# A change to a kernel

A Trainium2 kernel in raw Bass. Each change is traced through the code before it is run; then its result is given, and at the end why.

## The inputs

From the reference program:

~~~python
D_MODEL = 1024
BATCH = 1
SEQ = 512
DEPTH = 2
N_BRANCHES = 4
BRANCH_WIDTH = D_MODEL // 4
HEAD_DIM = 64
N_HEADS = BRANCH_WIDTH // HEAD_DIM
HGRN_CHUNK = 64
IDX_HEADS = 8
IDX_DIM = 32
TOPK_MAX = 256
Q_BLOCK = 128
ROPE_THETA = 10000.0
RWKV_W_LORA = 32
RWKV_A_LORA = 32
RWKV_V_LORA = 32
RWKV_G_LORA = 64
RWKV_COLS = 3 * BRANCH_WIDTH + RWKV_W_LORA + RWKV_A_LORA + RWKV_G_LORA
D_FF = 4 * D_MODEL
NORM_EPS = 1e-6
RWKV_GN_EPS = 64e-5
MASK_VALUE = -1e30
COL_SIZES = (
    BRANCH_WIDTH, BRANCH_WIDTH, BRANCH_WIDTH, BRANCH_WIDTH,
    BRANCH_WIDTH, BRANCH_WIDTH, BRANCH_WIDTH,
    IDX_HEADS * IDX_DIM, IDX_DIM, IDX_HEADS,
    RWKV_COLS,
    BRANCH_WIDTH, BRANCH_WIDTH, BRANCH_WIDTH, N_HEADS,
    N_BRANCHES * D_MODEL,
)
IN_COLS = sum(COL_SIZES)
kernel_name = 'hybrid_gated_hgrn2_dsa_rwkv7_fox'
F32 = jnp.float32
_drawn_inputs = setup_inputs
def setup_inputs(seed: int = 0) -> dict:
    key = jax.random.key(seed)
    ks = jax.random.split(key, 32)
    W = BRANCH_WIDTH
    def nrm(k, shape, scale):
        return scale * jax.random.normal(k, shape, F32)
    def gain(k, n):
        return 1.0 + nrm(k, (DEPTH, n), 0.02)
    return {
        'x': nrm(ks[0], (BATCH, SEQ, D_MODEL), 1.0),
        'norm_mix_pre': gain(ks[1], D_MODEL),
        'norm_mix_post': gain(ks[2], D_MODEL),
        'norm_mlp_pre': gain(ks[3], D_MODEL),
        'norm_mlp_post': gain(ks[4], D_MODEL),
        'w_in': nrm(ks[5], (DEPTH, D_MODEL, IN_COLS), D_MODEL ** -0.5),
        'w_branch': nrm(ks[6], (DEPTH, N_BRANCHES, W, D_MODEL), W ** -0.5),
        'w_out': nrm(ks[7], (DEPTH, D_MODEL, D_MODEL), D_MODEL ** -0.5),
        'hgrn_lb_logits': nrm(ks[8], (DEPTH, W), 1.0),
        'hgrn_norm_w': gain(ks[9], HEAD_DIM),
        'fox_f_bias': 2.0 + nrm(ks[10], (DEPTH, N_HEADS), 0.5),
        'rwkv_mu': jax.random.uniform(ks[11], (DEPTH, RWKV_COLS), F32),
        'rwkv_w0': -3.0 + nrm(ks[12], (DEPTH, W), 1.0),
        'rwkv_w2': nrm(ks[13], (DEPTH, RWKV_W_LORA, W), 0.5 * RWKV_W_LORA ** -0.5),
        'rwkv_a0': nrm(ks[14], (DEPTH, W), 0.5),
        'rwkv_a2': nrm(ks[15], (DEPTH, RWKV_A_LORA, W), RWKV_A_LORA ** -0.5),
        'rwkv_g2': nrm(ks[16], (DEPTH, RWKV_G_LORA, W), RWKV_G_LORA ** -0.5),
        'rwkv_k_k': 0.85 + nrm(ks[17], (DEPTH, W), 0.05),
        'rwkv_k_a': 1.0 + nrm(ks[18], (DEPTH, W), 0.05),
        'rwkv_r_k': nrm(ks[19], (DEPTH, N_HEADS, HEAD_DIM), 0.1),
        'rwkv_ln_w': gain(ks[20], W),
        'rwkv_ln_b': nrm(ks[21], (DEPTH, W), 0.02),
        'rwkv_v0': nrm(ks[22], (DEPTH - 1, W), 0.5),
        'rwkv_v1': nrm(ks[23], (DEPTH - 1, W, RWKV_V_LORA), W ** -0.5),
        'rwkv_v2': nrm(ks[24], (DEPTH - 1, RWKV_V_LORA, W), RWKV_V_LORA ** -0.5),
        'w_up': nrm(ks[25], (DEPTH, D_MODEL, D_FF), D_MODEL ** -0.5),
        'w_down': nrm(ks[26], (DEPTH, D_FF, D_MODEL), D_FF ** -0.5),
    }
def setup_inputs(seed=0):
    import zlib
    import numpy as np
    out = dict(_drawn_inputs(seed))
    spreads = {}
    factors = {'norm_mlp_pre': 2.72,
     'norm_mlp_post': 2.907,
     'hgrn_norm_w': 13.517,
     'rwkv_ln_w': 19.107,
     'rwkv_ln_b': 18.539,
     'norm_mix_post': 2.749,
     'fox_f_bias': 5.521,
     'rwkv_r_k': 4.058}
    for name, (base, spread) in spreads.items():
        noise = np.random.default_rng([zlib.crc32(name.encode()), seed]).standard_normal(out[name].shape)
        drawn = base * np.exp(spread * noise) if base else spread * noise
        out[name] = jnp.asarray(drawn.astype(out[name].dtype))
    for name, factor in factors.items():
        out[name] = (out[name] * factor).astype(out[name].dtype)
    return out
~~~

## The kernel

This version passes the check below. Parts that the changes do not touch are left out, as marked.

~~~python
import numpy as np
import concourse.bass as bass
from concourse import mybir
from contextlib import ExitStack
LAYERS, T, D = 2, 512, 1024
P = 128
KT = D // P
W = D // 4
HD = 64
H = W // HD
NT = T // P
FT = W // P
IH, IDIM, TOPK = 8, 32, min(256, T // 4)
# ... lines 14 to 19 left out
SLOTS, AHEAD = 4, 3
# ... lines 21 to 30 left out
UNIT = {name: (kind, "dve" if name in RAW[:3] else "act") for name, kind, _ in PROJ_A + PROJ_B + PROJ_C + PROJ_D}
UNIT.update({f"gate{n}": ("fm", "act") for n in range(4)}, out=("fm", "act"))
UNIT.update({f"branch{n}": ("br", "dve") for n in range(4)})
ORDER = [(name, 0, n) for name, _, n in PROJ_A + PROJ_B + PROJ_C]
ORDER += [("gate0", 0, 4), ("branch0", 0, 4), ("gate0", 4, 8), ("branch0", 4, 8), ("gate1", 0, 4)]
ORDER += [("branch1", 0, 4), ("gate1", 4, 8), ("branch1", 4, 8), ("dq", 0, 2), ("dk", 0, 2), ("gate2", 0, 3)]
ORDER += [("dv", 0, 2), ("gate2", 3, 4), ("branch2", 0, 4), ("gate2", 4, 8), ("branch2", 4, 8), ("gate3", 0, 4)]
ORDER += [("branch3", 0, 4), ("gate3", 4, 8), ("branch3", 4, 8), ("out", 0, KT)]
DENSE = [(name, i) + UNIT[name] for name, i0, i1 in ORDER for i in range(i0, i1)]
MLP0 = len(DENSE)
BANK0 = -MLP0 % 4
INDEX = {(n, i): k for k, (n, i, _, _) in enumerate(DENSE)}
# ... lines 43 to 45 left out
CHUNK_OF, FIRST_OF = [], []
for k, (name, i, kind, _) in enumerate(DENSE):
    if kind == "br" and i % 4:
        CHUNK_OF.append(CHUNK_OF[-1])
    else:
        CHUNK_OF.append(len(FIRST_OF))
# ... lines 52 to 56 left out
FREED_BY = [max(k for k in range(MLP0) if CHUNK_OF[k] == c) + (DENSE[FIRST_OF[c]][2:] == ("tm", "act") and DENSE[FIRST_OF[c]][1] == 0)
            for c in range(MLP_CHUNK0)] + list(range(MLP0, UNITS))
SKIPPED = (INDEX[("bq", 0)], INDEX[("bk", 0)])
assert (CHUNKS + len(SKIPPED)) % SLOTS == 0 and (MLP_CHUNK0 + len(SKIPPED)) % SLOTS == 0
SLOT = [(c + sum(CHUNK_OF[k] <= c for k in SKIPPED)) % SLOTS for c in range(CHUNKS + AHEAD + 1)]
LOADS = [SLOT[:CHUNKS].count(i) for i in range(SLOTS)]
LOADED = [SLOT[:c + 1].count(SLOT[c]) for c in range(CHUNKS)] + [LOADS[i] + 1 for i in range(AHEAD + 1)]
assert all(SLOT[CHUNK_OF[INDEX[(n, 0)]]] < SLOTS - 1 for n in ("ai", "bv", "dv"))
BEFORE = [max((b for b in range(c) if SLOT[b] == SLOT[c]), default=None) for c in range(CHUNKS)]
END, _n = [], 0
for _, _, kind, _ in DENSE:
    _n += FT if kind == "br" else KT
    END.append(_n)
def schedule():
    reach, taken, gated = {}, {}, {}
    at = 0
    def place(key, steps, limit):
        nonlocal at
        at = max(at, min(at + steps, END[INDEX[limit]]))
        reach[key], taken[key], gated[key] = at, at - TAKE_LAG, at - GATE_LAG
    def all_of(key, last):
        nonlocal at
        end = END[INDEX[last]]
        at = max(at, end)
        reach[key], taken[key], gated[key] = at, max(end, at - TAKE_LAG), max(end, at - GATE_LAG)
    all_of("A0", ("aq", 1))
    all_of("A", ("ag", 1))
    for lv in range(8):
        place(("a_level", lv), FILL["a_level"][lv], ("cl", 0))
    for c in range(NT + 1):
        place(("a_keys", c), FILL["a_keys"], ("cl", 0))
    for c in range(NT):
        place(("a_chunk", c), FILL["a_chunk"], ("cl", 0))
    for i in range(2):
        place(("a_norm", i), FILL["a_norm"], ("cl", 0))
    all_of("B", ("bv", 1))
    for r in range(7):
        place(("b_rope", r), FILL["b_rope"][r], ("branch0", KT - 1))
# ... lines 95 to 101 stand in the diff
        for n in range(2):
            place(("b_att", i, n), FILL["b_att"][n][i % 2], ("gate1", 3))
            taken[("b_att", i, n)] = held
    all_of("C", ("gate1", 3))
    place("c_start", FILL["c_start"], ("gate2", 2))
    for i in range(2):
        place(("c_prep", i), FILL["c_prep"][i], ("gate2", 2))
    for c in range(NT):
        for n in range(2):
            place(("c_mask", c, n), FILL["c_mask"], ("gate2", 2))
        for lv in range(1, 7):
            for n in range(2):
                place(("c_level", c, lv, n), FILL["c_level"][n], ("gate2", 2))
        for i in range(3):
            place(("c_out", c, i), FILL["c_out"][i], ("gate2", 2))
    for i in range(2):
        place(("c_norm", i), FILL["c_norm"], ("dv", 1))
    all_of("D", ("gate2", 3))
    for i in range(2):
        place(("d_prep", i), FILL["d_prep"], ("gate3", 3))
    taken[("d_prep", 1)] = at
    held = at
    for i in range(16):
        for n in range(2):
            place(("d_att", i, n), FILL["d_att"][n], ("gate3", 3))
# ... lines 127 to 131 left out
FILL = {"a_level": (8, 8, 8, 8, 8, 8, 8, 8), "a_keys": 2, "a_chunk": 2, "a_norm": 4, "b_rope": (8, 4, 4, 3, 3, 3, 3), "b_ix": 1, "b_topk": (5, 6),
# ... lines 133 to 144 left out
for name, n in (("ones", P), ("eps", 1), ("ident", P), ("blk", P), ("roth", P), ("roti", P), ("rep", P), ("reprot", P),
# ... lines 146 to 151 left out
def constants():
# ... lines 153 to 155 left out
    put("ident", (i == j) * 1.0)
# ... lines 157 to 190 left out
    def at(self, layer, k):
        return self.handle, layer * self.per_layer + k
    def up(self, times=1):
        self.count += times
        return self.handle, 1
def trunk_kernel(nc, x_in, wproj, wmerge, wrest, par_in, con_in, mask_in, rope_in, out):
# ... lines 197 to 201 left out
    with ctx:
# ... lines 203 to 205 left out
        def signal(name, per_layer):
            signals.append(Signal(ctx.enter_context(nc.semaphore(name)), name, per_layer))
            return signals[-1]
# ... lines 209 to 242 left out
        def C(name, lo=0, hi=P, n=P):
            return con[lo:hi, CC[name]:CC[name] + n]
# ... lines 245 to 248 left out
        def heads(ap):
            return ap.rearrange("p (h t) -> p h t", h=H)
        def over_heads(ap):
            return ap[:, None, :].to_broadcast([P, H, P])
# ... lines 253 to 260 left out
        def level(side, k):
            m = (side * len(LEVELS) + k) * P
            return over_heads(msk[:, m:m + P])
        def half(i):
            return slab[:, i // 2, (i % 2) * T:(i % 2 + 1) * T]
        c_halves = [half(i) for i in (24, 25, 26, 27, 28, 29, 31, 18, 19)]
        c_pairs = [slab[:, 12, :], slab[:, 13, :]]
        lora = par[:, NPAR:NPAR + 256]
        v1w = par[:, NPAR + 256:NPAR + 320].rearrange("p (t n) -> p t n", t=FT)
        v2w = par[0:32, NPAR + 320:NPAR + 576]
        once = ctx.enter_context(nc.semaphore("tables_loaded"))
        ones_loaded = ctx.enter_context(nc.semaphore("ones_loaded"))
        par_first = ctx.enter_context(nc.semaphore("params_first_loaded"))
        masks_loaded = ctx.enter_context(nc.semaphore("masks_loaded"))
        x_loaded = [ctx.enter_context(nc.semaphore(f"x_loaded_{i}")) for i in range(4)]
        masks_ready = ctx.enter_context(nc.semaphore("masks_ready"))
        cleared = ctx.enter_context(nc.semaphore("buffers_cleared"))
        carrier = ctx.enter_context(nc.semaphore("wait_carrier"))
        stored = ctx.enter_context(nc.semaphore("out_stored"))
        rope_in_ = signal("rope_loaded", 16)
        w_arrived = [ctx.enter_context(nc.semaphore(f"weights_arrived_{s}")) for s in range(SLOTS)]
        par_loaded = signal("params_loaded", 32)
        x_tiles = signal("x_updated", 2 * KT)
        dense_done = signal("dense_done", UNITS)
        w_hi_done = signal("weights_hi_ready", CHUNKS)
        w_split = signal("weights_split", CHUNKS)
        act_took = signal("act_took_dense", ACT0)
# ... lines 288 to 294 stand in the diff
        added = signal("squares_added", 2 * (KT - 2))
        xsummed = signal("x_squares_added", KT - 1)
        v_ready = signal("eps_term_ready", 1)
        rstd_done = signal("rstd_by_exp", 3)
        rstd_tr = signal("rstd_transposed", 1)
        rstd_col = signal("rstd_column_ready", 1)
        h_hi = signal("h_hi_ready", 2 * KT)
        h_ready = signal("h_ready", 2 * KT)
        h_raw = signal("h_normalized_raw", KT)
        h_norm_hi = signal("h_normalized_hi", KT)
        h_norm = signal("h_normalized", KT)
        a_prep = signal("a_gate_logit_ready", 1)
        a_ln = signal("a_log_gate_ready", 1)
        a_sig = signal("a_sigmoids_ready", 4)
        a_diff = signal("a_decay_exponents_ready", 7)
        a_exp = signal("a_decays_ready", 7)
        a_ops = signal("a_level_operands_ready", 8)
        a_kd = signal("a_key_exponents_ready", 1)
        a_kde = signal("a_key_decays_ready", 1)
        a_kops = signal("a_chunk_operands_ready", 1)
        a_sc = signal("a_scores_ready", 8 * NT)
        a_sc_used = signal("a_scores_taken", 8 * NT)
        a_tr = signal("a_keys_transposed", 4)
        a_tr_used = signal("a_keys_taken", 4)
# ... lines 319 to 370 left out
        c_m = signal("c_pairwise_ready", 6 * NT)
        c_mu = signal("c_pairwise_masked", 6 * NT)
        c_x1 = signal("c_inverse_started", NT)
# ... lines 374 to 379 left out
        c_u = signal("c_solution_ready", NT)
# ... lines 381 to 400 left out
        def _(sp):
# ... lines 402 to 418 left out
            with sp.Fori(0, LAYERS) as layer:
                def rows(src, per_layer, at, n=1):
                    return src[bass.ds(sp.snap(layer * per_layer + at), n)]
                for c in range(SLOTS, MLP_CHUNK0):
                    name, i, kind, _ = DENSE[FIRST_OF[c]]
                    sp.wait_ge(*dense_done.at(layer, FREED_BY[BEFORE[c]] + 1))
                    if kind == "br":
# ... lines 426 to 446 left out
        def _(pe):
# ... lines 448 to 450 left out
            with pe.Fori(0, LAYERS) as L:
# ... lines 452 to 460 left out
                def begin(d):
                    name, i, kind, _ = DENSE[d]
                    c = CHUNK_OF[d]
                    if kind == "br":
# ... lines 465 to 467 left out
                    if kind == "tm" or d == 0:
                        c += i == 0
                    if d == FIRST_OF[CHUNK_OF[d]]:
# ... lines 471 to 474 left out
                def dense(place_):
                    for s_ in range(step[0], REACH[place_]):
                        d = sum(e <= s_ for e in END)
                        name, i, kind, _ = DENSE[d]
                        k = s_ - (END[d - 1] if d else 0)
                        c = CHUNK_OF[d]
                        src = u if name in RAW or name == "out" else hn
                        if k == 0:
                            begin(d)
                        if name == "bs":
                            pe.wait_ge(*h_norm.at(L, k + 1))
                        o_ = bank(d)
                        if kind == "tm":
                            tt = 2 * i + k // 4
                            pair = SLOT[c - i]
                            for k_ in (2 * (k % 4), 2 * (k % 4) + 1):
                                ins = product3(o_[:, (tt % 2) * W:(tt % 2 + 1) * W].rearrange("p (a n) -> p a n", a=2),
                                               [h[:, k_, tt * P:(tt + 1) * P] for h in src],
                                               [w[:, pair:pair + 2, k_ * P:(k_ + 1) * P] for w in wsp], k_ == 0, k_ == KT - 1)
                        elif kind == "br":
                            ins = product3(o_[:, :], weights(c, i % 4 * FT + k), [v[:, int(name[-1]) % 2, k, :] for v in y],
                                           k == 0, k == FT - 1)
                        else:
                            ins = product3(o_[:, :], weights(c, k), [v[:, k, :] for v in src], k == 0, k == KT - 1)
                        if s_ + 1 == END[d]:
                            ins.then_inc(*dense_done.up())
                    step[0] = REACH[place_]
                def enter():
                    begin(0)
                    begin(1)
                    for k in range(KT):
# ... lines 506 to 511 left out
                        ins = mm(ps[4][:, :], C("ones"), xsq[:, k, :], start=k == 0, stop=k == KT - 1)
                    ins.then_inc(*sumsq.up())
                    step[0] = END[1]
                def norm_total(j, b, first):
                    pe.wait_ge(*added.at(L, (j + 1) // 2 * (KT - 2)))
                    mm(ps[b][:, :], C("ones"), rstd[:, :], start=first, stop=False)
                    pe.wait_ge(*squared.at(L, (j + 1) * KT))
                    mm(ps[b][:, :], C("ones"), tmp[:, (KT - 1) % 4, :], start=False, stop=True).then_inc(*sumsq.up())
                def attention(which, q, k, v, pt):
                    base = 16 * which
                    def logits(p):
# ... lines 523 to 533 left out
                        if not last:
                            for side in range(2):
                                mm(ps[4 + side][:, b * P:n], C("ident"), C("cneg"), start=False, stop=True).then_inc(*at_lg.up())
                    def transposed(i):
# ... lines 538 to 540 left out
                        for j in range(i // H + 1):
                            ins = pe.transpose(ps[6][:, j * P:(j + 1) * P], S(6 + i % 4 // 2, i % 2)[:, j * P:(j + 1) * P],
                                               C("ident"))
# ... lines 544 to 558 left out
                    for p in range(8):
                        if p + 1 < 8:
                            logits(p + 1)
                        dense(("bd"[which] + "_att", 2 * p, 0))
                        transposed(2 * p)
                        dense(("bd"[which] + "_att", 2 * p, 1))
                        if p:
                            outputs(p - 1)
                        dense(("bd"[which] + "_att", 2 * p + 1, 0))
                        transposed(2 * p + 1)
                        dense(("bd"[which] + "_att", 2 * p + 1, 1))
# ... lines 570 to 582 left out
                dense("A0")
                pe.wait_ge(once, ONCE)
                pe.wait_ge(*rstd_done.at(L, 1))
                for tt in range(NT):
                    ins = pe.transpose(ps[7][:, tt * P:(tt + 1) * P], rstd[:, tt * P:(tt + 1) * P], C("ident"))
                ins.then_inc(*rstd_tr.up())
                dense("A")
                pe.wait_ge(*rstd_col.at(L, 1))
                E, k_ = S(5), S(1)
                for lv in range(8):
                    dense(("a_level", lv))
# ... lines 594 to 611 left out
                dense(("a_keys", 0))
                pe.wait_ge(*a_kops.at(L, 1))
                for c in range(NT):
# ... lines 615 to 618 left out
                    for t in range(FT):
                        ins = pe.transpose(ps[4][:, t * P:(t + 1) * P], S(19)[:, t, c * P:(c + 1) * P], C("ident"))
                    ins.then_inc(*a_tr.up())
                    dense(("a_keys", c + 1))
# ... lines 623 to 625 left out
                pe.wait_ge(*act_took.at(L, TAKEN_BY["act"][INDEX[("ai", 1)]]))
                for c in range(NT):
# ... lines 628 to 645 left out
                    dense(("a_chunk", c))
                dense(("a_norm", 0))
                pe.wait_ge(*a_sq.at(L, 2))
                for t in range(FT):
                    mm(ps[4 + t][:, :], C("blk"), S(19, t), start=True, stop=True).then_inc(*a_ss.up())
                dense(("a_norm", 1))
                dense("B")
                pe.wait_ge(*a_var.at(L, 1))
                pe.wait_ge(*act_took.at(L, TAKEN_BY["act"][INDEX[("bs", 0)]]))
                for tt in range(NT):
                    ins = pe.transpose(ps[7][:, tt * P:(tt + 1) * P], small[:, tt * P:(tt + 1) * P], C("ident"))
                ins.then_inc(*b_iwt.up())
                for r, (src, t, con_name) in enumerate(((8, 0, "roth"), (8, 1, "roth"), (9, 0, "roth"), (9, 1, "roth"),
                                                        (11, 0, "roti"), (11, 1, "roti"))):
                    if r >= 2:
                        pe.wait_ge(*b_rope.at(L, r - 1))
                    mm(ps[4 + r % 2][:, :], C(con_name), S(src, t), start=True, stop=True).then_inc(*b_rot.up())
                    dense(("b_rope", r))
                mm(ps[6][:, :], C("rep", 0, IDIM), small[0:IDIM, :], start=True, stop=True).then_inc(*b_rep.up())
                pe.wait_ge(*b_rope.at(L, 5))
                mm(ps[4][:, :], C("reprot", 0, IDIM), small[0:IDIM, :], start=True, stop=True).then_inc(*b_rot.up())
                dense(("b_rope", 6))
                pe.wait_ge(*b_rope.at(L, 7))
                pe.wait_ge(*b_iwc.at(L, 1))
                n_ix = 0
                for b in range(1, NT):
                    for t in range(2):
                        if n_ix:
                            pe.wait_ge(*b_relu.at(L, n_ix))
                        for j in range(4):
                            lo = j * IDIM
                            mm(ps[4 + j][:, 0:(b + 1) * P], S(11)[lo:lo + IDIM, t, b * P:(b + 1) * P],
                               S(0, 1)[lo:lo + IDIM, 0:(b + 1) * P], start=True, stop=True).then_inc(*b_ix.up())
                        n_ix += 4
                        dense(("b_ix", n_ix - 1))
                pe.wait_ge(*b_relu.at(L, n_ix))
                dense(("b_topk", TOPK // 8 - 1))
# ... lines 683 to 688 stand in the diff
                pe.wait_ge(*c_mix.at(L, 2))
# ... lines 690 to 696 stand in the diff
                pe.wait_ge(*c_vhc.at(L, 1))
                for t in range(FT):
                    mm(ps[6 + t][:, :], v2w[:, t * P:(t + 1) * P], S(11, 0)[0:32, :], start=True, stop=True)\
                        .then_inc(*c_vg.up())
                pe.wait_ge(*c_sg.at(L, 4))
                for t in range(FT):
                    pe.wait_ge(*c_sq.at(L, t + 1))
                    mm(ps[4 + t][:, :], C("blk"), S(5, t), start=True, stop=True).then_inc(*c_ss.up())
                dense(("c_prep", 0))
                for t in range(FT):
                    pe.wait_ge(*c_vgs.at(L, 2))
                    pe.wait_ge(*c_bsq.at(L, 1 + t))
                    mm(ps[6 + t][:, :], C("blk"), S(0, t), start=True, stop=True).then_inc(*c_ss.up())
                dense(("c_prep", 1))
                pe.wait_ge(*c_til.at(L, 1))
                n_tr = 0
                for src in (8, 5, 14):
                    for half in range(2):
                        if n_tr >= 4:
                            pe.wait_ge(*c_tru.at(L, n_tr - 3))
                        for cc in range(2):
                            for t in range(FT):
                                ins = pe.transpose(ps[4 + n_tr % 4][:, cc * 256 + t * P:cc * 256 + (t + 1) * P],
                                                   S(src)[:, t, (2 * half + cc) * P:(2 * half + cc + 1) * P], C("ident"))
# ... lines 721 to 725 left out
                LTm, MTm, RBm, RKm, X_, XT_, R_, *PPs = c_halves
                for c in range(NT):
                    cs = slice(c * P, (c + 1) * P)
                    for i, ops in ((0, ((BB, AA), (KK, AA))), (2, ((BB, RT), (KK, RT))), (4, ((AA, BB),))):
# ... lines 730 to 732 left out
                        if i >= 4:
                            dense(("c_mask", c, 0))
                            pe.wait_ge(*c_mu.at(L, 6 * c + 2))
                        for m, (a_, b_) in enumerate(ops):
                            for t in range(FT):
                                for side in range(2):
# ... lines 739 to 741 left out
                                    if m == len(ops) - 1 and t == FT - 1:
                                        ins.then_inc(*c_m.up())
                    dense(("c_mask", c, 1))
                    pe.wait_ge(*c_mu.at(L, 6 * c + 6))
                    pe.wait_ge(*c_x1.at(L, c + 1))
                    for lv in range(1, 7):
# ... lines 748 to 763 left out
                        level_product(ps[4], LTm, X_, 0).then_inc(*c_pp.up())
                        dense(("c_level", c, lv, 0))
# ... lines 766 to 768 left out
                        if lv < 6:
                            level_product(ps[5], XT_, PP, 0).then_inc(*c_xx.up())
                        level_product(ps[6], PP, XT_, 1).then_inc(*c_xx.up())
                        dense(("c_level", c, lv, 1))
# ... lines 773 to 783 left out
                    dense(("c_out", c, 0))
                    pe.wait_ge(*c_bu.at(L, c + 1))
                    pe.wait_ge(*c_xxu.at(L, 11 * c + 11))
                    for h in range(H):
                        hs = slice(h * HD, (h + 1) * HD)
                        ins = mm(ps[5][:, hs], XT_[:, h * P:(h + 1) * P], R_[:, hs], start=True, stop=True)
                    ins.then_inc(*c_u.up())
                    dense(("c_out", c, 1))
# ... lines 792 to 814 left out
                    dense(("c_out", c, 2))
                pe.wait_ge(*c_yu.at(L, NT))
                pe.wait_ge(*c_st.at(L, NT + 1))
                for t in range(FT):
                    mm(ps[4 + t][:, :], C("blk"), S(3, t), start=True, stop=True).then_inc(*c_mean.up())
                dense(("c_norm", 0))
                for t in range(FT):
# ... lines 822 to 824 left out
                    mm(ps[6 + t][:, :], C("blk"), S(5, t), start=True, stop=True).then_inc(*c_var.up())
                dense(("c_norm", 1))
# ... lines 827 to 830 left out
                dense("D")
                pe.wait_ge(*y_ready.at(L, 2))
                dense(("d_prep", 0))
# ... lines 834 to 837 left out
                dense(("d_prep", 1))
                pe.wait_ge(*d_bcu.at(L, H))
                pe.wait_ge(*act_took.at(L, TAKEN_BY["act"][INDEX[("dv", 1)]]))
                attention(1, S(10), S(11), slab[:, 12, :].rearrange("p (c n) -> p c n", c=NT), 8)
                dense("branches")
                outs = INDEX[("out", 0)]
                begin(outs)
                begin(outs + 1)
                for k in range(KT):
                    pe.wait_ge(*m_split.at(L, k + 1))
                    for d in (outs, outs + 1):
                        ins = product3(bank(d)[:, :], weights(CHUNK_OF[d], k), [v[:, k, :] for v in u], k == 0, k == KT - 1)
# ... lines 850 to 852 left out
                dense("rest")
# ... lines 854 to 877 left out
                def eps_term(j):
                    if j == 10:
                        pe.wait_ge(*xsummed.at(L, KT - 1))
                        mm(ps[4][:, :], C("ones"), xsq[:, 0, :], start=True, stop=True).then_inc(*sumsq.up())
                    if j == 12:
                        pe.wait_ge(*v_ready.at(L, 1))
                        mm(ps[5][:, :], C("ones"), xsq[:, 1, :], start=True, stop=False)
# ... lines 885 to 889 left out
        def _(act):
            fn = act.activation
            def link(ins, sig=act_step):
                ins.then_inc(*sig.up())
                act.wait_ge(*sig.at(L, sig.count))
# ... lines 895 to 908 left out
            with act.Fori(0, LAYERS) as L:
# ... lines 910 to 934 left out
                place = [0]
                def gate_free(n, m):
                    g = n * 2 + m // 4 - 1
                    if g >= 0:
# ... lines 939 to 941 left out
                        else:
                            act.wait_ge(*product.at(L, TAKEN_BY["dve"][INDEX[("branch0", m_)]]))
# ... lines 944 to 946 left out
                def take_steps(steps, split_steps=0):
                    while place[0] < MLP0 and END[place[0]] <= steps:
                        d = place[0]
                        name, i, kind, by = DENSE[d]
                        c = CHUNK_OF[d]
# ... lines 952 to 971 left out
                        place[0] += 1
                        split_to(place[0])
                    while split_at[0] < MLP0 and END[split_at[0]] <= split_steps:
                        split_to(split_at[0] + 1)
                def split_to(last):
                    for d in range(split_at[0], last):
                        c = CHUNK_OF[d]
                        if c and (d == FIRST_OF[c] if DENSE[d][2] == "br" else d + 1 == MLP0 or CHUNK_OF[d + 1] > c):
                            hi_part(c + AHEAD)
                    split_at[0] = max(split_at[0], last)
# ... lines 982 to 1020 left out
                def attn_out(which, b):
                    act.wait_ge(*at_pv.at(L, which * NT + b + 1))
                    if b == 0 and which:
                        act.wait_ge(*dense_done.at(L, INDEX[("branch1", KT - 1)] + 1))
                    fn(y[0][:, 1, :, b * P:(b + 1) * P], ps[7][:, b % 2 * 256:b % 2 * 256 + 256].rearrange("p (t n) -> p t n", t=FT),
                       ACT.Copy).then_inc(*y_hi.up())
                hi_part(AHEAD)
# ... lines 1028 to 1032 left out
                norm_rstd(1, bias=C("eps", n=1))
                act.wait_ge(*lb_in.at(L, 1))
                fn(col[:, 7, 0:4], col[:, 6, 0:4], ACT.Exp).then_inc(*lb_exp.up())
                take_steps(END[INDEX[("aq", 0)]])
# ... lines 1037 to 1042 left out
                for m in range(4):
                    norm_hi(m)
                    if m == 1:
                        split_to(INDEX[("ag", 0)] + 1)
                take_steps(END[INDEX[("ag", 0)]])
                for m in range(4, KT):
                    norm_hi(m)
                take_steps(END[INDEX[("ag", 1)]])
# ... lines 1051 to 1103 left out
                take(("b_topk", TOPK // 8 - 1))
# ... lines 1105 to 1108 left out
                    t = i_ % FT
                    fn(S(2 + i_ // FT, t), ps[b][:, :], ACT.Sigmoid, bias=pcol("w0" if i_ < FT else "a0", t)).then_inc(*c_sg.up())
                for i_ in range(3):
                    lora_taken(i_, 4 + i_)
                lora_taken(3, 4)
                act.wait_ge(*c_vh.at(L, 1))
                fn(S(11, 0)[0:32, :], ps[5][0:32, :], ACT.Copy).then_inc(*c_vhc.up())
                for t in range(FT):
                    fn(S(5, t), S(13, t), ACT.Square, scale=pcol("kk", t)).then_inc(*c_sq.up())
                for t in range(FT):
                    act.wait_ge(*c_vg.at(L, t + 1))
                    fn(S(6, t), ps[6 + t][:, :], ACT.Sigmoid, bias=pcol("v0", t)).then_inc(*c_vgs.up())
                take("C")
                for t in range(FT):
                    fn(S(4, t), S(13, t), ACT.Copy, scale=pcol("kk", t))
                act.wait_ge(*c_sg.at(L, 4))
                for t in range(FT):
                    ins = fn(S(0, t), S(3, t), ACT.Identity, scale=pcol("ka", t), bias=col[:, 5, 6 + t:7 + t])
                ins.then_inc(*c_kf.up())
                act.preload_act_table(ACT.Ln)
                act.wait_ge(*c_ex.at(L, 1))
                fade = float(np.exp(-0.5))
                fn(slab[:, 6, :], slab[:, 1, :], ACT.Exp, scale=-fade)
# ... lines 1132 to 1138 stand in the diff
                fn(v1st[:, :, :].rearrange("p t n -> p (t n)"), slab[:, 14, :], ACT.Copy)
                take("c_start")
                take(("c_prep", 0))
                take(("c_prep", 1))
                tmf = [slab[:, i, :] for i in (1, 2, 4)]
                for n_tr in range(6):
                    act.wait_ge(*c_tr.at(L, n_tr + 1))
                    fn(tmf[n_tr // 2][:, (n_tr % 2) * T:(n_tr % 2 + 1) * T], ps[4 + n_tr % 4][:, :], ACT.Copy)\
                        .then_inc(*c_tru.up())
                X_, XT_, R_ = c_halves[4:7]
                for c in range(NT):
                    take(("c_mask", c, 1))
                    for k_ in range(11):
                        act.wait_ge(*c_xx.at(L, 11 * c + k_ + 1))
                        n = LEVELS[k_ // 2 + 1]
                        tgt, bk, side = (X_, 5, 0) if k_ % 2 == 0 and k_ < 10 else (XT_, 6, 1)
                        if k_ == 10:
                            ins = fn(halves(tgt, n, side), packed(ps[bk][:, 0:256], n), ACT.Copy)
                        else:
                            for r in range(2):
                                rs = slice(r * HD, (r + 1) * HD)
                                into = tgt[rs, :].rearrange("p (h r b two n) -> p h r b two n", r=2, two=2, h=H, n=n)[:, :, r, :, side, :]
                                from_ = ps[bk][rs, 0:256].rearrange("p (h r b n) -> p h r b n", r=2, h=H, n=n)[:, :, r, :, :]
# ... lines 1162 to 1170 left out
                    act.wait_ge(*c_u.at(L, c + 1))
# ... lines 1172 to 1191 left out
                fn(s5, s5, ACT.Ln, bias=C("ones", SM_F, SM_F + H, 1)).then_inc(*d_ln.up())
# ... lines 1193 to 1199 left out
                norm_rstd(2, bias=C("eps", n=1))
# ... lines 1201 to 1208 left out
                def split_ahead(q, j, times):
                    c = MLP_CHUNK0 + (j + AHEAD) % 16
                    s_ = (j + AHEAD) % SLOTS
                    assert SLOT[c] == s_
                    act.wait_ge(w_arrived[s_], L * (16 * LOADS[s_]) + q * 64 + 16 * (LOADED[c] + 4 * ((j + AHEAD) // 16)))
# ... lines 1214 to 1235 left out
        def _(pool):
            pool.memset(v1st[:, :, :], 0.0).then_inc(cleared, 1)
            for c in (1, 2):
                pool.wait_ge(w_hi_done.handle, c + 1)
                if c == 2:
                    pool.wait_ge(w_split.handle, 2)
                pool.tensor_tensor(wlo[:, c, :], wraw[:, c, :], whi[:, c, :].bitcast(f32), SUB).then_inc(w_split.handle, 1)
            with pool.Fori(0, LAYERS) as L:
                def lo_part(c):
                    pool.wait_ge(*w_hi_done.at(L, c + 1))
                    s_ = SLOT[c]
                    for n in range(4):
                        cs = slice(n * W, (n + 1) * W)
                        ins = pool.tensor_tensor(wlo[:, s_, cs], wraw[:, s_, cs], whi[:, s_, cs].bitcast(f32), SUB)
                    ins.then_inc(*w_split.up())
                def add_square(j, m):
                    first = j // 2 * (KT - 2)
                    pool.wait_ge(*squared.at(L, j * KT + m + 1))
                    if m > 1:
                        pool.wait_ge(*added.at(L, first + m - 1))
                    pool.tensor_tensor(rstd[:, :], rstd[:, :], tmp[:, m % 4, :], ADD).then_inc(*added.up())
                first_out = CHUNK_OF[INDEX[("out", 0)]]
                for c in range(AHEAD, MLP_CHUNK0 + AHEAD):
                    if 0 < c - AHEAD - first_out < KT - 1:
                        add_square(1, c - AHEAD - first_out)
# ... lines 1261 to 1267 stand in the diff
                pool.sem_inc(carrier, 1)
                pool.memset(acc[:, :, :], 0.0).then_inc(*acc0.up())
                def lo_ahead(q, j, times):
                    s_ = (j + AHEAD) % SLOTS
                    pool.wait_ge(*w_hi_done.at(L, q * 16 + (MLP_CHUNK0 + j + AHEAD + 1)))
                    for n in range(4):
                        cs = slice(n * W, (n + 1) * W)
                        ins = pool.tensor_tensor(wlo[:, s_, cs], wraw[:, s_, cs], whi[:, s_, cs].bitcast(f32), SUB)
                    ins.then_inc(*w_split.up(times))
                with pool.Fori(0, QUARTERS - 1) as q:
                    for j in range(16):
                        lo_ahead(q, j, QUARTERS - 1)
                for j in range(16):
                    lo_ahead(QUARTERS - 1, j, 1)
                    if j < KT - 1:
                        if j:
                            pool.wait_ge(*xsummed.at(L, j))
                        pool.tensor_tensor(xsq[:, 0, :], xsq[:, 0, :], xsq[:, j + 1, :], ADD).then_inc(*xsummed.up())
                    if j >= 10:
                        add_square(3, j - 9)
        @block.vector
        def _(dve):
            tt, ts, stt = dve.tensor_tensor, dve.tensor_scalar, dve.scalar_tensor_tensor
            def link(ins, sig=dve_step):
                ins.then_inc(*sig.up())
                dve.wait_ge(*sig.at(L, sig.count))
# ... lines 1294 to 1310 left out
            with dve.Fori(0, LAYERS) as L:
                def carry_wait():
                    dve.sem_inc(carrier, 1)
# ... lines 1314 to 1320 left out
                def residual_enter(j, src, gain, part, split_gain, first):
                    dve.wait_ge(*rstd_done.at(L, j))
                    base = dve_step.count
                    def add(m):
                        dve.wait_ge(*dve_step.at(L, base + m + 1))
# ... lines 1326 to 1330 left out
                    for m in range(KT + 2):
                        if m < KT:
                            stt(src[:, m, :], src[:, m, :], pcol(gain, m), rstd[:, :], MUL, MUL).then_inc(*dve_step.up())
# ... lines 1334 to 1340 left out
                place = [0]
                def gated(place_):
                    gated_to(GATED_TO[place_])
                def gated_to(steps):
                    while place[0] < MLP0 and END[place[0]] <= steps:
                        d = place[0]
                        name, m, kind, _ = DENSE[d]
                        if kind == "br":
                            n, g_ = int(name[-1]), tmp[:, m % 4, :]
                            dve.wait_ge(*dense_done.at(L, d + 1))
                            dve.wait_ge(*act_took.at(L, TAKEN_BY["act"][INDEX[(f"gate{n}", m)]]))
# ... lines 1352 to 1354 left out
                        place[0] += 1
# ... lines 1356 to 1360 left out
                def taken_raw(name, i):
                    d = INDEX[(name, i)]
# ... lines 1363 to 1394 left out
                for m in range(KT):
# ... lines 1396 to 1398 left out
                    if m == 3:
                        taken_raw("ag", 0)
                        dve.wait_ge(*a_ln.at(L, 1))
                        for t in range(FT):
                            carry_wait()
# ... lines 1404 to 1425 left out
                for lv in range(8):
                    for c in range(NT):
                        dve.wait_ge(*a_sc.at(L, lv * NT + c + 1))
                        if lv == 0:
                            tt(heads(AT[c]), heads(ps[4 + c][:, :]), over_heads(C("ident")), MUL).then_inc(*a_sc_used.up())
                        else:
                            carry_wait()
                            n_ = LEVELS[lv - 1]
                            dve.copy_predicated(halves(AT[c], n_, 1).rearrange("p (h b) n -> p h b n", h=H),
# ... lines 1435 to 1462 left out
                dve.wait_ge(*act_took.at(L, TAKEN_BY["act"][INDEX[("bv", 1)]]))
# ... lines 1464 to 1482 left out
                for b in range(1, NT):
# ... lines 1484 to 1495 left out
                    link(tt(sc[:, b * P:n], sc[:, b * P:n], C("cneg"), ADD))
                for r in range(TOPK // 8):
                    for b in range(1, NT):
                        n = (b + 1) * P
                        sc = scores(b)
                        carry_wait()
                        ins = dve.max(col[:, b, :], sc)
                    link(ins)
                    gated_to(GATED_TO[("b_topk", r)] - 2)
                    carry_wait()
# ... lines 1506 to 1510 left out
                    gated(("b_topk", r))
# ... lines 1512 to 1524 left out
                def softmax(which, bias, between=()):
# ... lines 1526 to 1537 left out
                    def masked(i):
# ... lines 1539 to 1544 left out
                        carry_wait()
# ... lines 1546 to 1563 left out
                dve.wait_ge(*act_took.at(L, TAKEN_BY["act"][INDEX[("cl", 0)]]))
                softmax(0, lambda b, h, n: C("cneg") if b == 0 else scores(b), ((3, 15, 1), (2, 14, 2), (1, 13, 2), (0, 12, 2)))
                dve.wait_ge(*c_sg.at(L, 2))
                for t in range(FT):
                    carry_wait()
# ... lines 1569 to 1582 left out
                link(tt(slab[:, 7, :], v1st[:, :, :].rearrange("p t n -> p (t n)"), slab[:, 14, :], SUB))
                link(stt(slab[:, 7, :], slab[:, 6, :], pcol("flag"), slab[:, 7, :], MUL, MUL))
                link(tt(slab[:, 14, :], slab[:, 14, :], slab[:, 7, :], ADD), c_ex)
                dve.wait_ge(*c_ss.at(L, 2))
                for t in range(FT):
                    ins = ts(S(5, t), ps[4 + t][:, :], 1e-24, None, ALU.max)
                ins.then_inc(*c_kkv.up())
                dve.wait_ge(*c_kf.at(L, 1))
                link(tt(slab[:, 13, :], slab[:, 13, :], slab[:, 0, :], MUL))
                for t in range(FT):
                    stt(S(0, t), S(12, t), pcol("rk", t), S(13, t), MUL, MUL).then_inc(*c_bsq.up())
                gated(("c_prep", 0))
                dve.wait_ge(*c_exd.at(L, 1))
                tt(slab[:, 6, :], slab[:, 6, :], slab[:, 12, :], MUL)
                dve.wait_ge(*c_kkr.at(L, 1))
                link(tt(slab[:, 4, :], slab[:, 4, :], slab[:, 5, :], MUL))
                link(tt(slab[:, 3, :], slab[:, 3, :], slab[:, 4, :], MUL))
                stt(slab[:, 7, :], slab[:, 7, :], -1.0, slab[:, 4, :], MUL, MUL)
                link(tt(slab[:, 5, :], slab[:, 8, :], slab[:, 3, :], MUL))
                dve.wait_ge(*c_ss.at(L, 4))
                for t in range(FT):
                    tt(S(0, t), ps[6 + t][:, :], S(14, t), MUL)
                link(tt(slab[:, 8, :], slab[:, 8, :], slab[:, 13, :], MUL), c_til)
                link(dve.memset(st[:, :, :], 0.0), c_st)
# ... lines 1607 to 1620 stand in the diff
                            pair = c_pairs[i // 2].rearrange("p (m t two n) -> p m t two n", m=2, two=2, n=P)
                            mask = C("slt" if i < 2 else "sle")[:, None, None, :].to_broadcast([P, 2, FT, P])
                            ins = tt(pair[:, :, :, i % 2, :], ps[4 + i][:, :].rearrange("p (m t n) -> p m t n", m=2, n=P),
                                     mask, MUL)
                        else:
                            carry_wait()
                            m0 = len(LEVELS) * P
# ... lines 1628 to 1636 stand in the diff
                        n = LEVELS[lv]
                        dve.copy_predicated(halves(PPs[lv % 2], n, 0).rearrange("p (h b) n -> p h b n", h=H),
                                            level_half(1, lv, n, 0), packed(ps[4][:, 0:256], n)
                                            .rearrange("p (h b) n -> p h b n", h=H)).then_inc(*c_ppu.up())
# ... lines 1641 to 1646 stand in the diff
                    link(ins)
                    for t in range(FT):
                        ins = ts(st[:, t, :], st[:, t, :], col[:, 3, t * NT + c:t * NT + c + 1], None, MUL)
                    link(ins, c_st)
                    gated(("c_out", c, 2))
                dve.wait_ge(*c_mean.at(L, 2))
                for t in range(FT):
                    ins = stt(S(3, t), ps[4 + t][:, :], -1.0 / HD, S(3, t), MUL, ADD)
                link(ins, c_cen)
                dve.wait_ge(*c_var.at(L, 2))
                for t in range(FT):
                    ins = ts(S(5, t), ps[6 + t][:, :], 1.0 / HD, GN_EPS, MUL, ADD)
                ins.then_inc(*c_vv.up())
                dve.wait_ge(*c_rr.at(L, 1))
                link(tt(slab[:, 3, :], slab[:, 3, :], slab[:, 5, :], MUL))
                for t in range(FT):
                    ins = ts(S(3, t), S(3, t), pcol("lnw", t), pcol("lnb", t), MUL, ADD)
                link(ins)
                link(tt(slab[:, 3, :], slab[:, 3, :], slab[:, 0, :], ADD))
                dve.wait_ge(*c_g.at(L, 2))
                for t in range(FT):
                    ins = tt(S(3, t), ps[4 + t][:, :], S(3, t), MUL)
                link(ins)
                gated("D")
                dve.wait_ge(*dense_done.at(L, INDEX[("branch0", KT - 1)] + 1))
# ... lines 1672 to 1676 left out
                gated_to(END[INDEX[("branch2", 1)]])
                dve.wait_ge(*d_ln.at(L, 1))
                link(tt(t5, t5, f_, SUB))
                carry_wait()
                dve.tensor_tensor_scan(c5, C("ones", SM_F, SM_F + H, P)[:, 0:1].to_broadcast([H, T]), t5, 0.0, MUL, ADD)\
# ... lines 1682 to 1691 left out
                carry_wait()
# ... lines 1693 to 1770 left out
def kernel(**inputs):
# ... lines 1772 to 1780 left out
    args = [nc.dram_tensor(k, v.shape, mybir.dt.from_np(v.dtype), kind="ExternalInput").ap() for k, v in arrays.items()]
    args.append(nc.dram_tensor("out", (P, KT * T), mybir.dt.float32, kind="ExternalOutput").ap())
# ... lines 1783 to 1786 left out
~~~

## The check

Each version is built for the chip and then run in the instruction-level simulator with its race detector on. The run must end, and the outputs must be finite and agree with the reference within bounds. A version can fail by a data race, a semaphore race, a deadlock, NaN or inf, wrong values, a read of memory that it has not written, or a refusal by the build. The simulator fills memory that was never written with NaN and refuses most reads of bytes that still belong to an earlier tile.

## Change 1, to the kernel above

~~~diff
--- before.py
+++ after.py
@@ -95,7 +95,7 @@
     for i in range(3 * IH):
         place(("b_ix", i), FILL["b_ix"], ("branch0", KT - 1))
     for r in range(TOPK // 8):
-        place(("b_topk", r), FILL["b_topk"][r // 8] + 4 * (r == TOPK // 8 - 1), ("gate1", 3))
+        place(("b_topk", r), FILL["b_topk"][r // 8] + 2 * (r == TOPK // 8 - 1), ("gate1", 3))
     taken[("b_topk", TOPK // 8 - 1)] = at
     held = at
     for i in range(16):
@@ -288,7 +288,7 @@
         dve_took = signal("dve_took_dense", DVE0 + 16 * QUARTERS)
         relu_done = signal("relu_ready", 8 * QUARTERS)
         hid_hi = signal("hidden_hi_ready", 8 * QUARTERS)
-        dve_step = signal("dve_step", 175)
+        dve_step = signal("dve_step", 171)
         act_step = signal("act_step", 7)
         squared = signal("squared", 4 * KT)
         sumsq = signal("sum_of_squares", 4)
@@ -683,6 +683,7 @@
                 attention(0, S(8), S(9), slab[:, 10, :].rearrange("p (c n) -> p c n", c=NT), 0)
                 pe.wait_ge(*at_pt.at(L, 16))
                 lora_out(2, 6)
+                dense("C")
                 pe.wait_ge(*c_sg.at(L, 1))
                 lora_out(3, 4)
                 pe.wait_ge(*c_sg.at(L, 2))
@@ -690,7 +691,6 @@
                 for t in range(FT):
                     ins = mm(ps[5][0:32, :], v1w[:, t, :], S(14, t), start=t == 0, stop=t == 1)
                 ins.then_inc(*c_vh.up())
-                dense("C")
                 dense("c_start")
                 pe.wait_ge(*at_o.at(L, NT))
                 pe.wait_ge(*c_sg.at(L, 3))
@@ -1132,7 +1132,7 @@
                 fn(slab[:, 8, :], slab[:, 1, :], ACT.Exp, scale=fade)
                 fn(slab[:, 7, :], slab[:, 2, :], ACT.Exp, scale=-fade)
                 fn(col[:, 3, :], col[:, 4, :], ACT.Exp, scale=-fade).then_inc(*c_exd.up())
-                split_to(INDEX[("branch1", 3)] + 1)
+                split_to(INDEX[("gate1", 4)] + 1)
                 act.wait_ge(*c_kkv.at(L, 1))
                 link(fn(slab[:, 5, :], slab[:, 5, :], ACT.Ln))
                 fn(slab[:, 5, :], slab[:, 5, :], ACT.Exp, scale=-0.5).then_inc(*c_kkr.up())
@@ -1261,7 +1261,7 @@
                     lo_part(c)
                     for d in range(MLP0):
                         name, m, kind, _ = DENSE[d]
-                        if kind == "br" and name != "branch0" and CHUNK_OF[d] == c - AHEAD:
+                        if kind == "br" and name != "branch0" and CHUNK_OF[d] == c - AHEAD - ((name, m // 4) == ("branch1", 0)):
                             pool.wait_ge(*product.at(L, TAKEN_BY["dve"][d]))
                             pool.tensor_tensor(acc[:, m, :], acc[:, m, :], tmp[:, m % 4, :], ADD).then_inc(*merged.up())
                 pool.wait_ge(*m_split.at(L, KT))
@@ -1607,14 +1607,13 @@
                 gated(("c_prep", 1))
                 LTm, MTm, RBm, RKm, X_, XT_, R_, *PPs = c_halves
                 dve.wait_ge(*c_tru.at(L, 6))
+                dve.tensor_copy(heads(X_), over_heads(C("ident")))
+                dve.tensor_copy(heads(XT_), over_heads(C("ident")))
                 link(dve.tensor_copy(heads(PPs[1]), over_heads(C("ident"))))
                 for c in range(NT):
                     def by_parity(ap, par):
                         return ap.rearrange("p (t two n) -> p t two n", two=2, n=P)[:, :, par, :]
                     gated(("c_mask", c, 0))
-                    dve.wait_ge(*c_m.at(L, 6 * c + 1))
-                    dve.tensor_copy(heads(X_), over_heads(C("ident")))
-                    link(dve.tensor_copy(heads(XT_), over_heads(C("ident"))))
                     for i in range(6):
                         dve.wait_ge(*c_m.at(L, 6 * c + i + 1))
                         if i < 4:
@@ -1628,9 +1627,10 @@
                             ins = dve.copy_predicated(by_parity(X_, i % 2), msk[:, m0:m0 + P][:, None, :].to_broadcast([P, FT, P]),
                                                       ps[i][:, 0:256].rearrange("p (t n) -> p t n", n=P))
                         ins.then_inc(*c_mu.up())
-                    dve.wait_ge(*c_mu.at(L, 6 * c + 2))
-                    carry_wait()
-                    dve.copy_predicated(heads(XT_), level(0, 0), heads(LTm)).then_inc(*c_x1.up())
+                        if i == 3:
+                            dve.wait_ge(*c_mu.at(L, 6 * c + 2))
+                            carry_wait()
+                            dve.copy_predicated(heads(XT_), level(0, 0), heads(LTm)).then_inc(*c_x1.up())
                     for lv in range(1, 7):
                         dve.wait_ge(*c_pp.at(L, 6 * c + lv))
                         carry_wait()
@@ -1641,6 +1641,10 @@
                         link(dve.tensor_copy(heads(PPs[(lv + 1) % 2]), over_heads(C("ident"))))
                         gated(("c_level", c, lv, 1))
                     gated(("c_out", c, 1))
+                    if c + 1 < NT:
+                        dve.tensor_copy(heads(X_), over_heads(C("ident")))
+                        dve.wait_ge(*c_u.at(L, c + 1))
+                        dve.tensor_copy(heads(XT_), over_heads(C("ident")))
                     dve.wait_ge(*c_s.at(L, c + 1))
                     for t in range(FT):
                         ins = tt(st[:, t, :], st[:, t, :], ps[7][:, t * HD:(t + 1) * HD], ADD)
~~~

### Trace

1. Diff in order.
- `b_topk` last fill: +4 becomes +2. This shifts `at`, `held` and the tables built from them.
- `dve_step` per layer: 175 becomes 171.
- PE: `dense("C")` moves ahead of `wait c_sg 1`, `lora_out(3, 4)`, the `c_sg`/`c_mix` waits and the `v1w` matmuls. Any steps left to it touch banks 0..3 and `dense_done`.
- ACT: `split_to` goes one unit further, from branch1,3 to gate1,4.
- Pool: the merge of branch1,0..3 moves one chunk later. It touches `acc`, `tmp` and `merged`.
- DVE: identity copies into `X_` and `XT_` leave the chunk head. They go before the loop and to the end of chunks 0..2, the `XT_` one behind `c_u`.
- DVE: the `XT_` seeding, which raises `c_x1`, moves to just after i == 3.

2. The `dve_step` count. Each of NT = 4 chunks loses one `link(dve.tensor_copy(heads(XT_), ...))`. The new copies carry no increment, and the existing `link` on `PPs[1]` stays. 175 - 4 = 171. The moved `copy_predicated` still raises `c_x1` once per chunk, 4 in all. Both counts balance.

3. First identities. `X_` is half 28 and `XT_` is half 29, the two halves of slab 14. Are old readers of slab 14 finished? PE transposes `S(14)` last in `for src in (8, 5, 14)`, and ACT raises `c_tru` to 6 only after waiting `c_tr` 6. ACT's copy of slab 14 into `v1st` stands earlier on the same queue. DVE's own read, `tt(S(0, t), ps[6 + t], S(14, t), MUL)`, is followed by links. `dve.wait_ge(*c_tru.at(L, 6))` precedes the new copies, so all three readers are covered. The removed wait, `c_m` 6c+1, is repeated as the first wait of the i loop.

4. Completion before the next use. The Trainium skill's Vector engine page says the DRAIN after each op does not make a same-engine read-after-write safe, and names a semaphore as one cure. For c = 0 the two copies stand before `link(... PPs[1] ...)`, on a strict FIFO queue, and that link waits for a later instruction's completion. For c = 1..3 the copies precede the `st` add and its `link(ins)`, then a second link. The predicated writes of the next chunk come after those links.

5. `X_` refilled at the end of chunk c without waiting for `c_u`: who still uses it? ACT writes `X_` at even `k_` below 10, last at k_ = 8 (level 5). PE last reads it in `level_product(ps[4], LTm, X_, 0)` at lv = 6, which raises `c_pp` to 6c+6. DVE waited for `c_pp` 6c+lv at lv = 6. For c = 0 that is 6, for c = 2 it is 18. The product `mm(ps[5], XT_, R_)` does not name `X_`. ACT's target after `c_u` lies in lines 1172 on and is not printed. No printed line touches `X_` there.

6. `XT_` refilled. Its last writer is ACT at k_ = 10. PE waits `c_xxu` 11c+11, reads `XT_` and raises `c_u`. DVE waits `c_u` c+1 before the copy, so both write and read are ordered. Can this wait hang? PE reaches `c_u` before the work behind `c_s`, on which DVE waited anyway, and `gated(("c_out", c, 1))` keeps its place before both. No new cycle arises. Chunk 3 refills nothing and nothing follows it.

7. Seeding after i == 3. `LTm` is the m = 0 half of `c_pairs[0]`, written at i = 0 and 1. The wait `c_mu` 6c+2 covers both. `XT_` is already identity. PE waits for `c_mu` 6c+6 and `c_x1` c+1 before the levels, and ACT writes `XT_` only after PE's `c_xx`. Banks 4 and 5 for i = 4, 5 are written by PE after `c_mu` 6c+2, so the DVE reads of them are past. The operands are the same as before the move.

8. `dense("C")` earlier. Does it need something ACT or DVE does only after `c_vh`? gate1,3 needs chunk G+3, where G is the chunk of gate1,0. Its high part is started when gate1,0 is split. In the earlier version PE also ran `dense("C")` before the `c_vg` matmuls, while ACT's `take("C")` stood after `wait c_vg`. Between `c_sg` and that wait ACT shows no take or split. So the split must already come early, unless the left-out lines 1105 to 1108 hold it. The banks for gate1,0..3 come from branch0,4..7, freed by DVE products. The GATED_TO values for attention are left out. PE had already passed attention with its fills, near the end of gate1, so most of these banks are needed there already.

9. The fill of +2. topk now sums to 40 + 48 + 2 = 90, and later places are capped by gate1,3. Does gate1,0 stay within `held`? With a phases of 64 + 10 + 8 + 8 = 90 steps, and a stretch ag1..bv1 of probably 11 units = 88, `at` would start 2 past bv1. Then 2 + 28 + 24 + 90 = 144, and with 56 for the c projections that is 88 into the gate0 stretch. END of gate1,0 is 32+8+32+8+8 = 88. The order lists are left out, so this is a plausible fit and no proof. A value of 88 would still take gate1,0.

10. `split_to(gate1,4)`. Call branch1's first chunk X. gate1,4 is X+1, so this adds `hi_part(X+4)`, which uses X's slot. SP loads it only after `dense_done` of branch1,3. ACT therefore may stall until PE ends branch1,3. PE can go through `c_start`, `c_prep` 0 and `c_prep` 1. Its waits there outside `dense` are `at_o`, `c_sg`, `c_vhc`, `c_sq`, `c_vgs` and `c_bsq`, the last from DVE behind `c_kf`, which ACT raised earlier. Only afterwards does PE wait for `c_til`, which needs `c_kkr` from behind the stall. So a hang needs `c_start` plus both `c_prep` fills below 8 steps. These FILL values are left out. The gates of branch1,0..3 are taken by `take("C")` at the latest, before the split, so banks are free.

11. Pool merge. branch1,0..3 now merge at c = X+4, after `lo_part(X+4)`, which waits for `hi_part(X+4)`. ACT's gate1,4 take may wait for `merged`. Would that be circular? ACT issues `hi_part(X+4)` in the explicit split, before `take("c_start")`. The two edits match exactly. branch1,4..7 merge at c = X+8, so `merged` keeps its order, and every unit is still met once because c - AHEAD - 1 stays in range.

12. Weighing. The data orders of the DVE hunk close mostly on printed lines. The riskiest access is the early refill of `X_`, closed by `dve.wait_ge(*c_pp.at(L, 6 * c + lv))` at lv = 6. The remaining risk is a hang through the early `hi_part(X+4)` or the early `dense("C")`, which depends on fills not printed. The paired split and merge edits fit the slot arithmetic. The forecast is a pass, with deadlock as the main alternative.

Verdict before the run: it passes the check (chance of passing: 73 in 100).

### Result

The version passed the check. It also gave the right result on a Trainium2 chip.

## Why change 1 passed

A near version deadlocked:

~~~text
DeadlockException: Deadlock detected!
simulate(): machine quiescent with 13 timeline(s) still parked — deadlock:
  Core 0: DVE waits for an instruction of its own.
  The program has branches, so an instruction said to be still to come may never run.
  Core 0: DVE is stuck at I-13287 (TensorTensor, kernel.py:1373): dve_step (Sem126) is 172 and must be >= 176. DVE I-13281 (TensorTensor, kernel.py:1372) adds 1 on each pass of its loop, and DVE is stuck in that loop at I-13287; 170 more instructions would add to it.
  Core 0: ACT is stuck at I-8727 (Activation, kernel.py:1035): bound_logits_ready (Sem163) is 1 and must
~~~

From that version to this one:

~~~diff
--- before.py
+++ after.py
@@ -289,5 +289,5 @@
         relu_done = signal("relu_ready", 8 * QUARTERS)
         hid_hi = signal("hidden_hi_ready", 8 * QUARTERS)
-        dve_step = signal("dve_step", 175)
+        dve_step = signal("dve_step", 171)
         act_step = signal("act_step", 7)
         squared = signal("squared", 4 * KT)
~~~

The easiest break is the per-layer count of `dve_step`. `link` raises the signal and waits on `sig.at(L, sig.count)`, and `at` returns `layer * self.per_layer + k`. The declared count must therefore equal the increments issued in one pass. The change removes `link(dve.tensor_copy(heads(XT_), ...))` from the loop over NT = 4 chunks. Its replacements are plain `dve.tensor_copy` calls, so 175 - 4 = 171, and `dve_step = signal("dve_step", 171)` matches.

The near version keeps 175. Layer 0 leaves the semaphore at 171, and the first increment of layer 1 makes it 172. The wait asks for 175 + 1 = 176, exactly as the message says, and names DVE waiting on itself. With 171 the target is 171 + 1 = 172. The rule comes from the code, and the message confirms it.

The data order also holds. The first `X_` and `XT_` copies stand behind `c_tru` 6. The `X_` refill comes after DVE's `c_pp` wait at lv = 6, PE's last printed read of `X_`. The `XT_` refill stands behind `dve.wait_ge(*c_u.at(L, c + 1))`. A later `link` follows the copies before the next predicated write.

The trace in hindsight. The forecast was right. Step 2 decided it: one link lost in each of four chunks, 175 - 4 = 171. The near run confirms the total, since 172 in layer 1 is 171 plus one. Step 12 named the `X_` refill as riskiest, while the shown near failure is the count that step 2 closed. Steps 8, 9 and 10 rested on left-out order lists, fills or GATED_TO values, and step 5 on unprinted ACT lines. The pass settles those doubts for this build: neither the earlier `dense("C")`, the shorter top-k fill, nor the longer `split_to` with the later Pool merge hangs, and no race was reported on the refills. The separate chip run also gave the right result.

To carry over. When a change adds or removes an instruction that raises a semaphore whose wait targets are the layer index times a declared per-layer count, recount the increments of one pass, loop trips included, and compare with that constant; a constant set too high, as in the near version, can hang the first such wait of the second layer, and one set too low makes the waits there ask for too little.
